# A change to a kernel

A Trainium2 kernel in Tile. Each change is traced through the code before it is run; then its result is given, and at the end why.

## The inputs

From the reference program:

~~~python
D_MODEL = 1024
BATCH = 1
SEQ = 256
DEPTH = 2
GRID_W = 64
CTX_LEN = 256
N_MIXERS = 2
N_A = (DEPTH + 1) // 2
N_B = DEPTH // 2
MLA_HEADS = 8
QK_NOPE = 128
QK_ROPE = 64
V_DIM = 128
QK_DIM = QK_NOPE + QK_ROPE
Q_LORA = 384
KV_LORA = 256
ROPE_THETA = 10000.0
Q_BLOCK = 128
GM_CHUNK = 128
GM_GROUPS = 8
GM_HALF = 2 * D_MODEL
GM_GROUP_DIM = GM_HALF // GM_GROUPS
FFN_HIDDEN = 4 * D_MODEL
N_MOD = 6
EPS = 1e-6
REL_BUCKETS = 32
REL_MAX_EXACT = 16
REL_MAX_DIST = 128
ATTN_HEADS = 8
GLA_HEADS = 4
GLA_DK = 64
GLA_DV = 128
GLA_RANK = 16
GLA_TAU = 16.0
GLA_CHUNK = 64
SWA_HEADS = ATTN_HEADS
SWA_KV_HEADS = 2
SWA_DH = 64
SWA_WINDOW = 128
MOBA_HEADS = ATTN_HEADS
MOBA_KV_HEADS = 2
MOBA_DH = 128
MOBA_BLOCK = 256
MOBA_TOPK = 3
MOBA_Q_CHUNK = 32
A_WIDTH = GLA_HEADS * GLA_DV
B_WIDTH = SWA_HEADS * SWA_DH
C_WIDTH = MOBA_HEADS * MOBA_DH
EVEN_WIDTH = A_WIDTH + B_WIDTH
EVEN_COLS = 2832
ODD_SPLITS = (C_WIDTH, MOBA_KV_HEADS * MOBA_DH, MOBA_KV_HEADS * MOBA_DH, C_WIDTH)
def setup_inputs(seed=0):
    out = dict(first_inputs(seed))
    for name, value in second_inputs(seed + 1).items():
        if name != "x":
            out[name + "_2"] = value
    return out
def setup_inputs(seed=0):
    import zlib
    import numpy as np
    out = dict(_drawn_inputs(seed))
    spreads = {}
    factors = {'ctx': 2.887,
     'norm_mix_g': 2.79,
     'mla_q_a_norm': 8.0,
     'mla_kv_a_norm': 8.0,
     'mla_q_norm': 8.0,
     'mla_k_norm': 8.0,
     'gm_ln_g': 4.91,
     'gm_ln_b': 8.0,
     'gm_bs': 4.926,
     'norm_gain_2': 3.822,
     'final_gain_2': 2.902,
     'rel_bias_2': 3.108,
     'gla_b_up_2': 3.451,
     'gla_norm_gain_2': 8.0,
     'swa_sinks_2': 8.0}
    for name, (base, spread) in spreads.items():
        noise = np.random.default_rng([zlib.crc32(name.encode()), seed]).standard_normal(out[name].shape)
        drawn = base * np.exp(spread * noise) if base else spread * noise
        out[name] = __import__('jax').numpy.asarray(drawn.astype(out[name].dtype))
    for name, factor in factors.items():
        out[name] = (out[name] * factor).astype(out[name].dtype)
    return out
~~~

## The kernel

This version passes the check below. Parts that the changes do not touch are left out, as marked.

~~~python
import math
from contextlib import ExitStack
import numpy as np
import concourse.bass as bass
import concourse.tile as tile
from concourse import mybir
from concourse._compat import with_exitstack
from concourse.masks import make_identity
F32 = mybir.dt.float32
F32R = mybir.dt.float32r
I32 = mybir.dt.int32
BF16 = mybir.dt.bfloat16
AF = mybir.ActivationFunctionType
ALU = mybir.AluOpType
AX = mybir.AxisListType
PSUM = bass.MemoryType.PSUM
DRAM = bass.MemoryType.DRAM
P = 128
D = 1024
S = 256
EPS = 1e-6
SLOT = 1024
N_RAW = 6
N_SPLIT = 6
AHEAD = 3
NB = 384
HOLD = 3
DRAIN = 3
SUMS = 1
ADA_PE = ((0, 2), (0, 4))
RS_MAGIC = -551520641.0
RS_A, RS_B, RS_C, RS_M = -2.668206250168118, 3.2009214969751634, -6.9879606582847655, 0.14064561923549743
class Stream:
    def __init__(self, nc, raw, hi, lo):
# ... lines 35 to 40 left out
        self.order = []
# ... lines 42 to 44 left out
        self.after = None
        self.behind = None
    def weight(self, ap, a, b):
        self.items.append(("w", ap, a, b))
        self.order.append(len(self.items) - 1)
    def action(self, ap, a, b, fn):
        self.items.append(("a", ap, a, b, fn))
    def raw_item(self, ap, a, b, fn):
        self.items.append(("a", ap, a, b, fn))
    def _dma(self):
        i = self.n_dma
        if i >= len(self.items):
            raise IndexError
        it = self.items[i]
        t = self.raw.tile([P, SLOT], F32, name="raw", tag="raw")
        v = t[:, :it[2] * it[3]].rearrange("p (a b) -> p a b", a=it[2])
        self.nc.sync.dma_start(out=v, in_=it[1])
        self.raws[i] = (t, v)
        self.n_dma += 1
    def _prep(self):
        with ExitStack() as es:
            if self.behind is not None:
                es.enter_context(self.behind[0].issue_after(self.behind[1]))
            self._prepare()
    def _prepare(self):
# ... lines 70 to 72 left out
        it = self.items[i]
        t, v = self.raws.pop(i)
        n = it[2] * it[3]
        if it[0] == "w":
            hi = self.hi.tile([P, SLOT], F32R, name="whi", tag="whi")
            lo = self.lo.tile([P, SLOT], F32R, name="wlo", tag="wlo")
# ... lines 79 to 89 left out
    def start(self):
        while self.n_dma < min(len(self.items), self.dma_limit, N_RAW):
            self._dma()
    def upto(self, i):
        while self.n_prep <= min(i, len(self.items) - 1):
            self._prep()
    def get(self, held=0):
        w = self.n_get
        self.n_get += 1
        i = self.order[w]
        first = self.order[w - held]
        last = min(w + self.ahead, len(self.order) - 1, w - held + N_SPLIT - 1)
        self.upto(i)
        self.upto(min(self.order[last], self.dma_limit - 1))
        return self.parts.pop(i)
@with_exitstack
def fused_kernel(ctx: ExitStack, tc: tile.TileContext, a, out):
    nc = tc.nc
    pe, act, dve, pool = nc.tensor, nc.scalar, nc.vector, nc.gpsimd
    const = ctx.enter_context(tc.tile_pool(name="const", bufs=1))
    keep = ctx.enter_context(tc.tile_pool(name="keep", bufs=1))
    rawp = ctx.enter_context(tc.tile_pool(name="rawp", bufs=N_RAW))
    hip = ctx.enter_context(tc.tile_pool(name="hip", bufs=N_SPLIT))
    lop = ctx.enter_context(tc.tile_pool(name="lop", bufs=N_SPLIT))
    sm = ctx.enter_context(tc.tile_pool(name="sm", bufs=2))
    accp = ctx.enter_context(tc.tile_pool(name="accp", bufs=3, space=PSUM))
    wkp = ctx.enter_context(tc.tile_pool(name="wkp", bufs=4, space=PSUM))
    stp = ctx.enter_context(tc.tile_pool(name="stp", bufs=1, space=PSUM))
    dram = ctx.enter_context(tc.tile_pool(name="dram", bufs=1, space=DRAM))
    def acc():
        return accp.tile([P, 512], F32, name="acc", tag="acc")
    def wk():
        return wkp.tile([P, 512], F32, name="wk", tag="wk")
    def small(n, name, dt=F32):
        return sm.tile([P, n], dt, name=name, tag=name)
    def mm(o, l, r, start, stop_):
        pe.matmul(o, l, r, start=start, stop=stop_)
    def mm3(o, l, r, start, stop_):
        mm(o, l[0], r[0], start, False)
        mm(o, l[0], r[1], False, False)
        mm(o, l[1], r[0], False, stop_)
    def split(src, hi, lo):
        act.activation(out=hi, in_=src, func=AF.Copy)
        dve.tensor_tensor(out=lo, in0=src, in1=hi.bitcast(F32), op=ALU.subtract)
    def stt(o, i0, sc, i1, op0, op1, **kw):
        return dve.scalar_tensor_tensor(out=o, in0=i0, scalar=sc, in1=i1, op0=op0, op1=op1, **kw)
    def tt(o, i0, i1, op):
        dve.tensor_tensor(out=o, in0=i0, in1=i1, op=op)
    def ts(o, i, s1, s2, op0, op1):
        dve.tensor_scalar(out=o, in0=i, scalar1=s1, scalar2=s2, op0=op0, op1=op1)
    def ts1(o, i, s1, op0):
        dve.tensor_scalar(out=o, in0=i, scalar1=s1, scalar2=None, op0=op0)
    def rsqrt(o, ss, n, inv, mul=1.0, pool_=None):
        pool_ = pool_ or sm
        v = pool_.tile([P, n], F32, name="rv", tag=f"rv{n > 16}")
        t = pool_.tile([P, n], F32, name="rt", tag=f"rt{n > 16}")
        y = pool_.tile([P, n], I32, name="ry", tag=f"ry{n > 16}")
# ... lines 147 to 150 left out
        def w():
            if n == 1:
                stt(t, yf, v, yf, ALU.mult, ALU.mult)
            else:
                tt(t, yf, yf, ALU.mult)
                tt(t, t, v, ALU.mult)
# ... lines 157 to 162 left out
        def op(o_, i, s1, s2=None, op0=ALU.add, op1=None):
            if s2 is None:
                pool.tensor_scalar(out=o_, in0=i, scalar1=s1, scalar2=None, op0=op0)
            else:
                pool.tensor_scalar(out=o_, in0=i, scalar1=s1, scalar2=s2, op0=op0, op1=op1)
        def mul_(o_, i, j):
            pool.tensor_tensor(out=o_, in0=i, in1=j, op=ALU.mult)
# ... lines 170 to 185 left out
    def gained_split(o, g, hi, lo):
        act.activation(out=hi, in_=o, func=AF.Copy, scale=g)
        stt(lo, o, g, hi.bitcast(F32), ALU.mult, ALU.subtract)
    def square_sum(src, dst, pool_=None):
        n = src.shape[-1]
        j = (pool_ or sm).tile([P, D if pool_ else NB], BF16, name="junk", tag="junk", bufs=1)
        act.activation(out=j[:, :n], in_=src, func=AF.Square, accum_out=dst)
    cc = const.tile([P, 8, 32], F32, name="cc")
    pool.memset(cc, 0.0)
    craw = const.tile([P, 2, 8], F32, name="craw")
    nc.sync.dma_start(out=craw[:, 0, :], in_=a["c"].rearrange("o (p j) -> p (o j)", j=8))
    nc.sync.dma_start(out=craw[:, 1, :], in_=a["c_ctx"].rearrange("(p j) -> p j", j=8))
    act.activation(out=cc[:, :, 0:2].rearrange("p j s -> p s j"), in_=craw, func=AF.Silu)
    ident = const.tile([P, P], F32, name="ident")
    make_identity(nc, ident)
    ones = const.tile([P, P], F32, name="ones")
    pool.memset(ones, 1.0)
    sel = const.tile([P, 32], F32, name="sel")
    dve.tensor_reduce(out=sel, in_=ident.rearrange("p (q r) -> p r q", q=4), axis=AX.X, op=ALU.add)
    xT = keep.tile([P, 8, S], F32, name="xT")
    VEC = [[("ada_b", 96), ("norm_mix_g", 16)],
# ... lines 207 to 210 left out
    def columns(i, pool_, eng):
        n = sum(g[1] for g in VEC[i])
        rows = pool_.tile([n, P], F32, name=f"rows{i}")
# ... lines 214 to 224 left out
        def finish():
            o = wk()
            pe.transpose(o[:, 0:n], rows, ident[0:n, 0:n])
            c = const.tile([P, n], F32, name=f"vcol{i}")
            act.activation(out=c, in_=o[:, 0:n], func=AF.Copy)
            r = 0
            for nm, cnt in VEC[i]:
                col[nm] = c[:, r:r + cnt]
                r += cnt
        return finish
    st = Stream(nc, rawp, hip, lop)
    def cols(w, k0, kn, c0, cn):
        return w[k0 * P:(k0 + kn) * P, c0:c0 + cn].rearrange("(k p) n -> p k n", p=P)
# ... lines 238 to 242 left out
    def ada_mac(i, chunk, j):
        def fn(v):
            if j == 0:
                t = keep.tile([P, D], F32, name="adaacc", tag="adaacc", bufs=2)
                ada_acc[i, chunk] = t
                ts1(t, v[:, 0, :], cc[:, 0, 0:1], ALU.mult)
            else:
                t = ada_acc[i, chunk]
                stt(t, v[:, 0, :], cc[:, j, 0:1], t, ALU.mult, ALU.add)
            if j == 7:
                ada_pending.append((i, chunk, st.n_prep))
        return fn
    def ada_pe(i, chunk, j):
        def fn(v):
            if j == 0:
                ada_acc[i, chunk] = bank()
            o = ada_acc[i, chunk]
            for q in range(4):
                mm(o[q * 32:(q + 1) * 32, 0:256], cc[:, j, :], v[:, 0, q * 256:(q + 1) * 256], j == 0, j == 7)
            if j == 7:
                m2 = sm.tile([P, S], F32, name="sqx", tag="sqx")
                act.activation(out=m2, in_=ada_acc.pop((i, chunk))[:, 0:256], func=AF.Copy)
                ada_summed.append((i, chunk, m2, st.n_prep))
        return fn
    def ada_after():
        if ada_summed and st.n_prep >= ada_summed[0][3] + DRAIN:
            ada_drain()
        if ada_pending and st.n_prep >= ada_pending[0][2] + 1:
            ada_sum()
    def ada_sum():
        i, chunk, _ = ada_pending.pop(0)
        t = ada_acc.pop((i, chunk))
        red = small(32, "red")
        for h in range(2):
            o = wk()
            dve.transpose(out=o, in_=t[:, h * 512:(h + 1) * 512])
            dve.tensor_reduce(out=red[:, h * 16:(h + 1) * 16], in_=o.rearrange("p (b r) -> p b r", r=32),
                              axis=AX.X, op=ALU.add)
        ada_summed.append((i, chunk, red, st.n_prep))
    def ada_drain():
        i, chunk, red, _ = ada_summed.pop(0)
        o = wk()
        if red.shape[-1] == S:
            for h in range(2):
                mm(o[:, h * 4:h * 4 + 4], red[:, h * P:(h + 1) * P], ident.rearrange("p (q r) -> p r q", q=4)[:, 0], True, True)
            o = o[:, 0:8].rearrange("p (h q) -> p q h", h=2)
        else:
            for m in range(4):
                mm(o[m * 32:(m + 1) * 32, 0:8], sel, red.rearrange("p (k m) -> p m k", m=4)[:, m], True, True)
            o = o[:, 0:8].rearrange("p (q h) -> p q h", h=2)
        c = const.tile([P, 8], F32, name=f"mod{i}_{chunk}")
        mod[i, chunk] = c
        two = lambda ap: ap.rearrange("p (q h) -> p q h", h=2)
        tt(two(c), o, two(ada_b[i][:, chunk * 8:chunk * 8 + 8]), ALU.add)
        if chunk in (1, 4):
            stt(c, c, 1.0, gmix[i] if chunk == 1 else gffn[i], ALU.add, ALU.mult)
    def ada_need(i, *chunks):
        while any((i, c) not in mod for c in chunks):
            if ada_summed:
                ada_drain()
            elif ada_pending:
                ada_sum()
            else:
                st.upto(st.n_prep)
    def ada_items(lst):
        r = []
        for i, chunk in lst:
            for j in range(8):
                r.append(("a", adw[i][:, j:j + 1, chunk * D:(chunk + 1) * D], 1, D,
                          (ada_pe if (i, chunk) in ADA_PE else ada_mac)(i, chunk, j)))
        return r
    def add(weights, extra=(), share=1.0):
        e = ada_items(extra)
        n, done = (len(weights) - 4) * share, 0
        for i, w in enumerate(weights):
            while done < len(e) and done * n <= (i - 4) * len(e):
                st.items.append(e[done])
                done += 1
            st.weight(*w)
        for x in e[done:]:
            st.items.append(x)
    def grid(w, rows, c0, c1, kt=4, cn=256):
        return [(cols(w, k, kt, c, cn), kt, cn) for c in range(c0, c1, cn) for k in range(0, rows // P, kt)]
    st.after = ada_after
# ... lines 327 to 334 left out
    add(grid(a["mla_wo"][0], D, 0, D), [(0, 4)], 0.5)
    w1 = grid(a["ffn_w1"][0], D, 0, 4096)
    add(w1[:6])
    st.action(a["gm_ws"][0].rearrange("g p q -> p g q"), 8, P, lambda v: gm_weights(v))
    add(w1[6:8])
    st.action(a["gm_bs"][0:1].rearrange("o g p -> o (g p)").to_broadcast([P, D]).unsqueeze(1), 1, D, lambda v: gm_bias(v))
    add(w1[8:], [(0, 5), (1, 0)])
    add(grid(a["ffn_w2"][0], 4096, 0, D), [(1, 1), (1, 2)], 0.7)
    w_ = [(cols(a["gm_w_in"][0], k, 2, 2048 + n * 512, 512), 2, 512) for n in range(4) for k in range(0, 8, 2)]
    wu = grid(a["gm_w_in"][0], D, 0, 2048)
    add(wu[:2] + w_ + wu[2:], [(1, 3)])
    add(grid(a["gm_w_out"][0], 2048, 0, D), [(1, 4)], 0.7)
    w1 = grid(a["ffn_w1"][1], D, 0, 4096)
    add(w1[:8])
    bscr = dram.tile([8, 2 * NB], F32, name="bscr")
    for i, off in enumerate((NB, P, 0)):
        src = bass.AP(tensor=bscr.tensor, offset=bscr.offset + off, ap=[[1, P], [2 * NB, 8], [1, P]])
        st.action(src, 8, P, lambda v, i=i: bias_tile(i, v))
    add(w1[8:], [(1, 5)])
    add(grid(a["ffn_w2"][1], 4096, 0, D))
    we, wd = a["w_in_even_2"][0], a["w_in_odd_2"][0]
    AV, AG, AD = (512, 352), (1216, 336), (864, 352)
    def nat(w, c0, cn):
        return [(cols(w, k, 2, c0, cn), 2, cn) for k in range(0, 8, 2)]
    def pair(w, c0):
        return grid(w, D, c0, c0 + 256)
    def halves(w, order):
        return [(cols(w, 2 * k, 2, c, 512), 2, 512) for c in (0, 512) for k in order]
    EV_ORDER, OD_ORDER = (2, 3, 0, 1), (0, 1, 2, 3)
# ... lines 364 to 369 left out
    add(halves(a["w_out_odd_2"][0], OD_ORDER))
    gm = {}
    def gm_weights(v):
        both = late.tile([P, 24, P], F32, name="mixing", tag="tables")
        wsT, gm["bias"] = both[:, 0:8], both[:, 8:24]
        gm["wsT"] = wsT
        for g4 in range(2):
            o = wk()
            for g in range(4):
                pe.transpose(o[:, g * P:(g + 1) * P], v[:, g4 * 4 + g, :], ident)
            w = wsT[:, g4 * 4:g4 * 4 + 4].rearrange("p g q -> p (g q)")
            act.activation(out=w, in_=o, func=AF.Copy)
    def gm_bias(v):
        b = gm["bias"]
        for c in range(16):
            g = c // 2
            if c % 8 == 0:
                o = wk()
                mm(o, ones, gm["wsT"][:, g:g + 4].rearrange("p g q -> p (g q)"), True, True)
            stt(b[:, c], o[:, g % 4 * P:(g % 4 + 1) * P], col["gm_ln_b"][:, c:c + 1],
                v[:, 0, g * P:(g + 1) * P], ALU.mult, ALU.add)
    def bias_tile(i, v):
        if i == 0:
            gm["btile"] = late.tile([P, 24, P], F32, name="btile", tag="tables").rearrange("p (i h) k -> p i h k", i=3)
        for h4 in range(2):
            o = wk()
            mm(o, gm["flip"], v[:, h4 * 4:h4 * 4 + 4].rearrange("p h k -> p (h k)"), True, True)
            act.activation(out=gm["btile"][:, i, h4 * 4:h4 * 4 + 4].rearrange("p h k -> p (h k)"), in_=o, func=AF.Copy)
    def bias_rows(fp):
        rel = late.tile([33, 8], F32, name="rel")
        pool.memset(rel, -1e30)
        pool.dma_start(out=rel[0:32, :], in_=a["rel_bias_2"])
        gm["flip"] = late.tile([P, P], F32, name="flip")
        pool.dma_start(out=gm["flip"], in_=a["flip"])
        for i in range(2):
            tab = fp.tile([P, 512], F32, name="relu", tag="relu")[0:33, 0:NB]
            pool.dma_start(out=tab, in_=a["buckets"][:, i * NB:(i + 1) * NB])
            o = wk()
            mm(o[0:8, 0:NB], rel, tab, True, True)
            brow = fp.tile([P, 512], F32, name="sq", tag="sq")[0:8, 0:NB]
            act.activation(out=brow, in_=o[0:8, 0:NB], func=AF.Copy)
            pool.dma_start(out=bscr[:, i * NB:(i + 1) * NB], in_=brow)
    def square_parts(k, xk, nstat):
        n = nstat["sums"]
        if k == 0:
            nstat["sum"] = sm.tile([P, S], F32, name="sqa", tag="sqa", bufs=1)
        sq = nstat["sum"] if k == 0 else sm.tile([P, S], F32, name="sqx", tag="sqx")
# ... lines 417 to 422 left out
        def sums():
            o = nstat["bank"]
            for t in range(2):
                c = t * n + k - 8 + n
                mm(o[:, c:c + 1], sq[:, t * P:(t + 1) * P], ones[:, 0:1], True, True)
        return sums
    def finish_tile(k, ps, g, nstat):
        xk = xT[:, k, :]
        if g is not None:
            stt(xk, ps, g[:, k:k + 1], xk, ALU.mult, ALU.add)
        else:
            tt(xk, xk, ps, ALU.add)
        return square_parts(k, xk, nstat)
    def bank():
        return stp.tile([P, 512], F32, name="stat", tag="stat")
    def new_stat(sums=SUMS):
        return {"bank": bank(), "sums": sums}
    def out_proj(kt, rhs, finish):
        later = []
        for j in range(4):
            y = [acc(), acc()]
            for b in range(kt // 4):
                w = st.get()
                for i in range(2):
                    c = slice(i * P, (i + 1) * P)
# ... lines 448 to 457 left out
    def out_halves(order, rhs, finish):
        later = []
        for j in range(2):
            y = [acc(), acc(), acc(), wk()]
            for n, kp in enumerate(order):
                w = st.get()
                for i in range(4):
                    c = slice(i * P, (i + 1) * P)
                    for k in range(2):
                        mm3(y[i][:, 0:S], (w[0][:, k, c], w[1][:, k, c]), rhs(2 * kp + k), n == 0 and k == 0,
                            n == 3 and k == 1)
                while later:
                    later.pop(0)()
# ... lines 471 to 475 left out
    def token_rsqrt(rc, stat):
        n = stat["sums"]
        s_ = stat["bank"][:, 0:2 * n]
        if n > 1:
            s_ = small(2, "ssx")
            dve.tensor_reduce(out=s_, in_=stat["bank"][:, 0:2 * n].rearrange("p (t k) -> p t k", t=2), axis=AX.X,
                              op=ALU.add)
        rsqrt(rc, s_, 2, 1.0 / D)
    def spread(o, rc):
        diag = [sm.tile([P, P], F32, name=f"diag{t}", tag=f"diag{t}", bufs=1) for t in range(2)]
        for t in range(2):
            ts1(diag[t], ident, rc[:, t:t + 1], ALU.mult)
        for t in range(2):
            mm(o[:, t * P:(t + 1) * P], ones, diag[t], True, True)
    def modulated(stat, scale, shift, hT, dst, func):
        sh = shift.unsqueeze(2).to_broadcast([P, 8, 2])
        act.activation(out=hT[0][:, :, S:S + 2], in_=sh, func=AF.Copy)
        tt(hT[1][:, :, S:S + 2], sh, hT[0][:, :, S:S + 2].bitcast(F32), ALU.subtract)
        for k in range(8):
            gained_split(xT[:, k, :], scale[:, k:k + 1], hT[0][:, k, 0:S], hT[1][:, k, 0:S])
        st.ahead = 2
        ws = [st.get(), st.get(1)]
        st.ahead = AHEAD
        rb = stat["bank"][:, S:2 * S]
        with tc.manual_schedule(engines={mybir.EngineType.DVE}):
            rc = small(2, "rstd2")
            token_rsqrt(rc, stat)
            spread(rb, rc)
            rbs = sm.tile([P, S], F32, name="rstd", tag="rstd", bufs=1)
        o = [acc(), acc()]
        for k in range(8):
            w = ws[k // 4]
            for i in range(2):
                c = slice(i * P, (i + 1) * P)
                mm3(o[i][:, 0:S + 2], (w[0][:, k % 4, c], w[1][:, k % 4, c]), (hT[0][:, k, 0:S + 2], hT[1][:, k, 0:S + 2]),
                    k == 0, k == 7)
        with tc.manual_schedule(engines={mybir.EngineType.DVE}):
            ts_, end = {}, None
            for k in range(9):
                if k < 8:
                    t = ts_[k] = sm.tile([P, S], F32, name="modt", tag="modt")
                    stt(t, xT[:, k, :], scale[:, k:k + 1], rb, ALU.mult, ALU.mult)
                    act.activation(out=hT[0][:, k, 0:S], in_=t, func=AF.Identity, bias=shift[:, k:k + 1])
                if k == 0:
                    act.activation(out=rbs, in_=rb, func=AF.Copy)
                if k > 0:
                    q = k - 1
                    done = stt(hT[1][:, q, 0:S], ts_.pop(q), shift[:, q:q + 1], hT[0][:, q, 0:S].bitcast(F32), ALU.add,
                        ALU.subtract)
                    end = done if k == HOLD else end
                if k == 2:
                    cb = small(2, "cb")
                    for i in range(2):
                        dve.tensor_copy(out=cb[:, i:i + 1], in_=o[i][:, S:S + 1])
                        tt(dst[:, i], o[i][:, 0:S], rbs, ALU.mult)
        st.behind = (tc, end.ins if hasattr(end, "ins") else end)
        for i in range(2):
            act.activation(out=dst[:, i], in_=dst[:, i], func=func, bias=cb[:, i:i + 1])
    def transposed_pair(rhs, bank=wk):
        ws = [st.get(), st.get(1)]
        o = bank()
        for i in range(2):
            c = slice(i * P, (i + 1) * P)
            for k in range(8):
                w = ws[k // 4]
                mm3(o[:, i * S:(i + 1) * S], (w[0][:, k % 4, c], w[1][:, k % 4, c]), (rhs[0][:, k, 0:S], rhs[1][:, k, 0:S]),
                    k == 0, k == 7)
        return o
    with ExitStack() as es:
        m1 = es.enter_context(tc.tile_pool(name="m1", bufs=1))
        cqT = [m1.tile([P, 3, S], F32R, name=f"cqT{i}") for i in range(2)]
        ckT = [m1.tile([P, 2, 512], F32R, name=f"ckT{i}") for i in range(2)]
        kpe = m1.tile([P, 4, 64], F32, name="kpe")
        sspe = m1.tile([P, 4], F32, name="sspe")
        rk = m1.tile([P, 4], F32, name="rk")
        rq = m1.tile([P, 2], F32, name="rq")
        rq2 = m1.tile([P, 2], F32, name="rq2")
        ropeq = [m1.tile([P, 2, 64], F32, name=f"ropeq{i}") for i in range(2)]
        qk1 = m1.tile([P, 1], F32, name="qk1")
        def rope(dst, src, tab, t, heads, rot):
            b = lambda ap, n: ap.unsqueeze(1).to_broadcast([P, heads] + n)
            g = lambda ap: ap.rearrange("p h (g f e) -> p h g f e", g=2, f=2)
            tg = tab[1][:, t, :].rearrange("p (g f e) -> p g f e", g=2, f=2)
            for f in range(2):
                tt(g(rot)[:, :, :, f], g(src)[:, :, :, 1 - f], b(tg[:, :, f], [2, 16]), ALU.mult)
            tt(dst, src, b(tab[0][:, t, :], [64]), ALU.mult)
            tt(dst, dst, rot, ALU.add)
        with ExitStack() as e0:
            m0 = e0.enter_context(tc.tile_pool(name="m0", bufs=1))
            vec = [columns(0, m0, nc.sync), columns(1, m0, pool)]
            xc = m0.tile([P, 4, D], F32, name="xc")
            adr = {}
            def ada_dma(k):
                adr[k] = m0.tile([P, 8, 2, P], F32, name="adr", tag="adr", bufs=4)
                for chunk in range(2):
                    nc.sync.dma_start(out=adr[k][:, :, chunk], in_=adw[0][:, :, chunk * D + k * P:chunk * D + (k + 1) * P])
# ... lines 572 to 575 left out
            cosn = m0.tile([P, 2, 64], F32, name="cosn")
            sinn = m0.tile([P, 2, 64], F32, name="sinn")
            gpe = m0.tile([P, 2, 64], F32, name="gpe")
            ropek = [m0.tile([P, 2, 64], F32, name=f"ropek{i}") for i in range(2)]
# ... lines 580 to 588 left out
            kva = [acc(), acc(), acc(), stp.tile([P, 512], F32, name="stat", tag="stat")]
            mcs, hcs, cps = {}, {}, {}
            cT = m0.tile([P, 8, S], F32, name="cT")
            hx = [m0.tile([P, 8, S], F32R, name=f"hx{i}") for i in range(2)]
            rr = m0.tile([P, 4], F32, name="rr")
            ss4 = m0.tile([P, 4], F32, name="ss4")
            rb = m0.tile([P, 512], F32, name="rb")
            def col_sum(k):
                w = adr.pop(k)
                o = wk()
                for j in range(8):
                    q = slice(j % 4 * 32, j % 4 * 32 + 32)
                    mm(o[q, 0:S], cc[:, j, :], w[:, j].rearrange("p c n -> p (c n)"), j < 4, j >= 4)
                if k + 4 < 8:
                    ada_dma(k + 4)
                cps[k] = o
            def col_copy(k):
                m2 = m0.tile([P, S], F32, name="m2", tag="m2", bufs=2)
                act.activation(out=m2, in_=cps[k][:, 0:S], func=AF.Copy)
                cps[k] = m2
            def col_turn(k):
                m2 = cps[k]
                o = cps[k] = wk()
                for chunk in range(2):
                    mm(o[:, chunk * 2:chunk * 2 + 2], m2[:, chunk * P:(chunk + 1) * P], sel[:, 0:2], True, True)
            def col_end(k):
                o = cps.pop(k)
                mc = m0.tile([P, 4], F32, name="mc", tag="mc", bufs=3)
                ts1(mc[:, 0:2], o[:, 0:2], ada_b[0][:, k:k + 1], ALU.add)
                ts(mc[:, 2:4], o[:, 2:4], ada_b[0][:, 8 + k:9 + k], 1.0, ALU.add, ALU.add)
                ts1(mc[:, 2:4], mc[:, 2:4], gmix[0][:, k:k + 1], ALU.mult)
                mcs[k] = mc
            def mod_h(k):
                mc = mcs.pop(k)
                hc = [m0.tile([P, S], F32R, name=f"hc{i}", tag=f"hc{i}", bufs=2) for i in range(2)]
                dst = ((xT, (hx[0][:, k, :], hx[1][:, k, :])), (cT, hc))
                tmp = [sm.tile([P, S], F32, name="modt", tag="modt") for _ in range(2)]
                for s_, (src, _) in enumerate(dst):
                    stt(tmp[s_], src[:, k, :], mc[:, 2 + s_:3 + s_], rb[:, s_ * S:(s_ + 1) * S], ALU.mult, ALU.mult)
                for s_, (_, (hi, lo)) in enumerate(dst):
                    act.activation(out=hi, in_=tmp[s_], func=AF.Identity, bias=mc[:, s_:s_ + 1])
                for s_, (_, (hi, lo)) in enumerate(dst):
                    stt(lo, tmp[s_], mc[:, s_:s_ + 1], hi.bitcast(F32), ALU.add, ALU.subtract)
                hcs[k] = hc
            def kv_down(k, wkv, side):
                for t4 in (2 * side, 2 * side + 1):
                    tok = slice(t4 % 2 * P, (t4 % 2 + 1) * P)
                    hk = [hcs[k][i][:, tok] if side else hx[i][:, k, tok] for i in range(2)]
                    mm3(kva[t4][:, 0:320], hk, (wkv[0][:, k % 2, :], wkv[1][:, k % 2, :]), k == 0, k == 7)
            with tc.manual_schedule(engines={mybir.EngineType.PE, mybir.EngineType.DVE, mybir.EngineType.Activation}):
# ... lines 639 to 655 left out
                diag = [m0.tile([P, P], F32, name="diag", tag="diag", bufs=4) for _ in range(4)]
# ... lines 657 to 702 left out
            ssk = m0.tile([P, 4], F32, name="ssk")
            ckn = xc[:, :, 0:256]
            rot = m0.tile([P, 1, 64], F32, name="rot")
# ... lines 706 to 730 left out
            ssq = m0.tile([P, 2], F32, name="ssq")
# ... lines 732 to 742 left out
        m2p = es.enter_context(tc.tile_pool(name="m2p", bufs=2))
        m3p = es.enter_context(tc.tile_pool(name="m3p", bufs=1))
        qn = [m3p.tile([P, 8, S], F32R, name=f"qn{i}") for i in range(2)]
        qp = [m3p.tile([P, 4, S], F32R, name=f"qp{i}") for i in range(2)]
        rqh = m3p.tile([P, 4, 2, 2], F32, name="rqh")
        kv = {}
        def proj_q(p):
            wa, wb = st.get(), st.get(1)
            q = m2p.tile([P, 2, 2, 192], F32, name="q", tag="q")
            ss = small(4, "ssqh")
            for t in range(2):
                ps = acc()
                tok = slice(t * P, (t + 1) * P)
                for k in range(3):
                    w = (wa[0][:, k], wa[1][:, k]) if k < 2 else (wb[0][:, 0], wb[1][:, 0])
                    mm3(ps[:, 0:384], (cqT[0][:, k, tok], cqT[1][:, k, tok]), w, k == 0, k == 2)
                act.activation(out=q[:, t].rearrange("p h d -> p (h d)"), in_=ps[:, 0:384], func=AF.Copy)
                for h in range(2):
                    square_sum(ps[:, h * 192:(h + 1) * 192], ss[:, t * 2 + h:t * 2 + h + 1])
            qr = m2p.tile([P, 2, 2, 64], F32, name="qr", tag="qr", bufs=1)
            rot = m2p.tile([P, 2, 64], F32, name="rotq", tag="rotq", bufs=1)
# ... lines 764 to 775 left out
            r = rqh[:, p]
            pool.tensor_tensor(out=ssv, in0=ssv, in1=rq2.unsqueeze(2).to_broadcast([P, 2, 2]), op=ALU.mult)
            rsqrt_pool(r.rearrange("p t h -> p (t h)"), ss, 4, 1.0 / 192, mul=192.0 ** -0.5)
            pool.tensor_tensor(out=r, in0=r, in1=rq.unsqueeze(2).to_broadcast([P, 2, 2]), op=ALU.mult)
        def proj_kv(p, part):
            if part == 0:
                kv[p] = {"w": st.get(), "n": m2p.tile([P, 4, 2, 2, P], F32, name="kvn", tag="kvn"),
# ... lines 783 to 785 left out
            for t4 in (2 * part, 2 * part + 1):
                ps = acc()
                tok = slice(t4 * P, (t4 + 1) * P)
                for k in range(2):
                    mm3(ps, (ckT[0][:, k, tok], ckT[1][:, k, tok]), (w[0][:, k], w[1][:, k]), k == 0, k == 1)
                act.activation(out=n[:, t4].rearrange("p h s d -> p (h s d)"), in_=ps, func=AF.Copy,
                               scale=rk[:, t4:t4 + 1])
                for h in range(2):
# ... lines 794 to 797 left out
            s3 = ss.rearrange("p (t h) -> p t h", t=4)
            pool.tensor_tensor(out=s3, in0=s3, in1=sspe.unsqueeze(2).to_broadcast([P, 4, 2]), op=ALU.add)
            rsqrt_pool(r, ss, 8, 1.0 / 192)
            r3 = r.rearrange("p (t h) -> p t h", t=4).unsqueeze(3)
            kr = d["kr"] = m2p.tile([P, 4, 2, 64], F32, name="kr", tag="kr")
# ... lines 803 to 806 left out
        def trans_k(p):
            d = kv[p]
            for i in range(2):
                d["kn", i] = m2p.tile([P, 2, 512], F32R, name=f"kn{i}", tag=f"kn{i}")
                d["kp", i] = m2p.tile([P, 512], F32R, name=f"kp{i}", tag=f"kp{i}")
# ... lines 812 to 822 left out
        def a_scores(u):
            h, t = units[u]
            d, hh = kv[h // 2], h % 2
            o = wk()
            tok = slice(t * P, (t + 1) * P)
            r = slice(hh * 64, hh * 64 + 64)
            mm3(o, (qn[0][:, h, tok], qn[1][:, h, tok]), (d["kn", 0][:, hh], d["kn", 1][:, hh]), True, False)
            mm3(o, (qp[0][r, h // 2, tok], qp[1][r, h // 2, tok]), (d["kp", 0][r], d["kp", 1][r]), False, True)
            S_ps[u] = o
        def a_softmax(u):
# ... lines 833 to 835 left out
            r = rqh[:, h // 2, t, h % 2:h % 2 + 1]
            dve.tensor_reduce(out=nm, in_=o, axis=AX.X, op=ALU.max, negate=True)
            tt(nm, nm, r, ALU.mult)
            e = m2p.tile([P, 512], F32, name="pr", tag="pr", bufs=3)
# ... lines 840 to 844 left out
        def a_trans(u):
            e = P_sb.pop(u)
            h, t = units[u]
            o = wk()
            for j in range(4):
                pe.transpose(o[:, j * P:(j + 1) * P], e[:, j * P:(j + 1) * P], ident)
            if t == 0:
                PT[h] = m2p.tile([P, 4, S], F32, name="pT", tag="pT")
            tok = slice(t * P, (t + 1) * P)
            act.activation(out=PT[h][:, :, tok], in_=o.rearrange("p (k q) -> p k q", k=4), func=AF.Copy)
        def a_out(h):
            d, hh = kv[h // 2], h % 2
            pt = PT.pop(h)
            o = acc()
            for j in range(4):
                mm(o[:, 0:S], d["n"][:, j, hh, 1], pt[:, j], j == 0, j == 3)
            split(o[:, 0:S], qn[0][:, h], qn[1][:, h])
        proj_kv(0, 0)
# ... lines 863 to 870 left out
        st.ahead = 0
        for u in range(16):
            p, i = u // 4, u % 4
            if u % 2 == 0 and u > 0:
                a_out(u // 2 - 1)
            if p + 1 < 4:
# ... lines 877 to 886 left out
        st.ahead = AHEAD
        a_out(7)
        ada_need(0, 2)
        stat = new_stat()
        out_proj(8, lambda k: (qn[0][:, k], qn[1][:, k]), lambda k, ps: finish_tile(k, ps, mod[0, 2], stat))
    late = ctx.enter_context(tc.tile_pool(name="late", bufs=1))
    def new_hT():
        return [late.tile([P, 8, S + 4], F32R, name=f"hT{i}", tag=f"hT{i}") for i in range(2)]
    def ffn(i, stat):
        hT = new_hT()
        ada_need(i, 3, 4)
        with ExitStack() as es:
            fp = es.enter_context(tc.tile_pool(name=f"ffn{i}", bufs=2))
            f1 = es.enter_context(tc.tile_pool(name=f"ffnh{i}", bufs=1))
            if i == 0:
                bias_rows(fp)
            hid = [f1.tile([P, 32, S], F32R, name=f"hid{j}") for j in range(2)]
            first = fp.tile([P, 512], F32, name="relu", tag="relu")
            modulated(stat, mod[i, 4], mod[i, 3], hT, first.rearrange("p (j t) -> p j t", j=2), AF.Relu)
            for g in range(16):
                r = fp.tile([P, 512], F32, name="relu", tag="relu") if g else first
                q = fp.tile([P, 512], F32, name="sq", tag="sq")
                hh = hid[0][:, 2 * g:2 * g + 2].rearrange("p h t -> p (h t)")
                hl = hid[1][:, 2 * g:2 * g + 2].rearrange("p h t -> p (h t)")
# ... lines 911 to 916 left out
            stat = new_stat()
            out_proj(32, lambda k: (hid[0][:, k], hid[1][:, k]), lambda k, ps: finish_tile(k, ps, mod[i, 5], stat))
        return stat
    stat = ffn(0, stat)
    hT = new_hT()
    ada_need(1, 0, 1)
    with ExitStack() as es:
        gp = es.enter_context(tc.tile_pool(name="gp", bufs=2))
        g1 = es.enter_context(tc.tile_pool(name="g1", bufs=1))
        v = g1.tile([P, 2, 2048], F32, name="v")
        wsT, biasT = gm["wsT"], gm["bias"]
        ug = [g1.tile([P, 16, S], F32R, name=f"ug{i}") for i in range(2)]
        stats = [g1.tile([P, 4, 6], F32, name=f"stats{t}") for t in range(2)]
        u0 = g1.tile([P, 2, S], F32, name="u0")
        modulated(stat, mod[1, 1], mod[1, 0], hT, u0, AF.Gelu)
        for n in range(4):
            cs = slice(n * 512, (n + 1) * 512)
            ps = [acc(), acc()]
            ws_ = [st.get(i) for i in range(4)]
            for t in range(2):
                tok = slice(t * P, (t + 1) * P)
# ... lines 938 to 954 left out
        for n in range(8):
            if n:
                o = transposed_pair(hT)
                u = gp.tile([P, 2, S], F32, name="u", tag="u", bufs=3)
# ... lines 959 to 962 left out
            tmp = gp.tile([P, 2, S], F32, name="mixed", tag="mixed")
            for i in range(2):
                c = 2 * n + i
                for t in range(2):
                    mm(m[:, i * S + t * P:i * S + (t + 1) * P], v[:, t, c * P:(c + 1) * P], wsT[:, n, :], True, True)
                stt(tmp[:, i, :].rearrange("p (t q) -> p t q", t=2),
                    m[:, i * S:(i + 1) * S].rearrange("p (t q) -> p t q", t=2), lng[:, c:c + 1],
# ... lines 970 to 973 left out
        stat = new_stat()
        out_proj(16, lambda k: (ug[0][:, k], ug[1][:, k]), lambda k, ps: finish_tile(k, ps, mod[1, 2], stat))
    stat = ffn(1, stat)
    def head_scores(q, k, own_first):
        o = wk()
        if own_first:
            mm(o[:, 0:P], q[:, P:S], k[:, P:S], True, True)
            mm(o[:, P:S], q[:, P:S], k[:, 0:P], True, True)
        else:
            mm(o[:, 0:S], q[:, P:S], k, True, True)
        mm(o[:, S:NB], q[:, 0:P], k[:, 0:P], True, True)
        return o
    def head_softmax(o, h, own_first, scale, pool_, sink=None):
        s = pool_.tile([P, NB], F32, name="hs", tag="hs", bufs=3)
        i0 = 1 if own_first else 0
        two = lambda ap: ap.rearrange("p (i k) -> p i k", i=2)
        stt(two(s[:, 0:S]), two(o[:, 0:S]), scale[:, 1:2], gm["btile"][:, i0:i0 + 2, h], ALU.mult, ALU.add)
        stt(s[:, S:NB], o[:, S:NB], scale[:, 0:1], gm["btile"][:, 1, h], ALU.mult, ALU.add)
        nm = small(2, "nm2")
        su = small(2, "su2")
        rng = (slice(S, NB), slice(0, S))
        for t in range(2):
            dve.tensor_reduce(out=nm[:, t:t + 1], in_=s[:, rng[t]], axis=AX.X, op=ALU.max, negate=True)
        if sink is not None:
            ts1(nm, nm, sink[1], ALU.min)
# ... lines 999 to 1010 left out
    def head_trans(s, own_first, pool_):
        o = wk()
        for j, src in enumerate((2, 1, 0) if own_first else (2, 0, 1)):
            pe.transpose(o[:, j * P:(j + 1) * P], s[:, src * P:(src + 1) * P], ident)
        pt = pool_.tile([P, NB], F32, name="hpt", tag="hpt", bufs=3)
        act.activation(out=pt, in_=o[:, 0:NB], func=AF.Copy)
        return pt
    def head_out(o, v0, v1, pt):
        mm(o, v0, pt[:, 0:S], True, False)
        mm(o[:, P:S], v1, pt[:, S:NB], False, True)
    def pipeline(first, second):
        held = {}
        def step(h):
            if h > 0:
                pt = held.pop(h - 1)
                pt = second[0](pt)
            if h < 8:
                held[h] = first(h)
            if h > 0:
                second[1](h - 1, pt)
        return step
    def gained(gain):
        hT = new_hT()
        for k in range(8):
            t = sm.tile([P, S], F32, name="modt", tag="modt")
            ts1(t, xT[:, k, :], gain[:, k:k + 1], ALU.mult)
            split(t, hT[0][:, k, 0:S], hT[1][:, k, 0:S])
        return hT
    def factors(stat, pool_, scale):
        rc, rs, rh = [pool_.tile([P, 2], F32, name=n) for n in ("rc", "rs", "rh")]
        token_rsqrt(rc, stat)
        ts1(rs, rc, scale, ALU.mult)
        ts1(rh, rc, 0.5, ALU.mult)
        return rc, rs, rh
    def along(rc, pool_):
        o = wk()
        spread(o[:, 0:S], rc)
        rb = [pool_.tile([P, S], F32, name=f"rb{i}") for i in range(2)]
        for i in range(2):
            act.activation(out=rb[i], in_=o[:, 0:S], func=AF.Copy, scale=(1.0, 0.5)[i])
        return [r.unsqueeze(1).to_broadcast([P, 2, S]) for r in rb]
    def natural(hT, cn, kb, evac):
        ws_ = [st.get(i) for i in range(8 // kb)]
        ps = [acc(), acc()]
        for t in range(2):
            tok = slice(t * P, (t + 1) * P)
            for kk in range(8):
                w = ws_[kk // kb]
                mm3(ps[t][:, 0:cn], (hT[0][:, kk, tok], hT[1][:, kk, tok]), (w[0][:, kk % kb], w[1][:, kk % kb]),
                    kk == 0, kk == 7)
            evac(t, ps[t])
    def gate_pair(hT, g, rbh, pool_):
        o = transposed_pair(hT, acc)
        x = pool_.tile([P, 2, S], F32, name="halfx", tag="halfx", bufs=1)
        tt(x, o.rearrange("p (h t) -> p h t", h=2), rbh, ALU.mult)
        act.activation(out=g, in_=x, func=AF.Tanh)
        stt(g, g, 1.0, x, ALU.add, ALU.mult)
    with ExitStack() as es:
        ep = es.enter_context(tc.tile_pool(name="ep", bufs=1))
        e2 = es.enter_context(tc.tile_pool(name="e2", bufs=2))
        U = ep.tile([P, P], F32, name="U")
        V = ep.tile([P, P], F32, name="V")
        M = ep.tile([P, P], F32, name="M")
# ... lines 1074 to 1076 left out
        wup = ep.tile([17, 256], F32, name="wup")
        pool.dma_start(out=wup[0:16, :], in_=a["gla_w_up_2"][0])
        pool.dma_start(out=wup[16:17, :], in_=a["gla_b_up_2"])
        sink = ep.tile([P, 8], F32, name="sink")
        pool.dma_start(out=sink, in_=a["swa_sinks_2"].to_broadcast([P, 8]))
        nsink = ep.tile([P, 8], F32, name="nsink")
        ts1(nsink, sink, -1.0, ALU.mult)
        adT = ep.tile([32, S], F32, name="adT")
        pool.memset(adT, 1.0)
        attT = [ep.tile([P, 4, P], F32, name=f"attT{i}") for i in range(2)]
        for par in range(2):
            pool.memset(attT[par], 0.0)
        cT = [ep.tile([P, 8, S], F32R, name=f"cT{i}") for i in range(2)]
        rc, rs, rh = factors(stat, ep, 0.125)
        hT = gained(g2[0])
        av = ep.tile([P, 2, 512], F32, name="av")
        adn = ep.tile([P, 2, 16], F32, name="adn")
        ag = ep.tile([P, 2, 512], F32, name="ag")
        kn = ep.tile([P, 2, 256], F32, name="knat")
        kbv = ep.tile([P, 2, 256], F32, name="kbv")
        def ev(dst, lo_, src):
            def fn(t, ps):
                act.activation(out=dst[:, t, lo_:lo_ + src.stop - src.start], in_=ps[:, src], func=AF.Copy,
                               scale=rc[:, t:t + 1])
            return fn
        def ev_gate(lo_, src):
            def fn(t, ps):
                g = ag[:, t, lo_:lo_ + src.stop - src.start]
                act.activation(out=g, in_=ps[:, src], func=AF.Tanh, scale=rh[:, t:t + 1])
                stt(g, g, 1.0, ps[:, src], ALU.add, ALU.mult)
            return fn
        def ev_ad(t, ps):
            ev(adn, 0, slice(160, 176))(t, ps)
            ev(av, 352, slice(0, 160))(t, ps)
            ev_gate(0, slice(176, 352))(t, ps)
# ... lines 1112 to 1120 left out
        la = ep.tile([P, 3, 256], F32, name="la", tag="la")[:, 0:2]
        laf = la.rearrange("p t d -> p (t d)")
        kd = ep.tile([P, 2, 256], F32, name="kd")
# ... lines 1124 to 1130 left out
        bqT = ep.tile([P, 4, S], F32, name="bqT")
        bgT = ep.tile([P, 4, S], F32, name="bgT")
        def queries(i):
            o = transposed_pair(hT, acc)
            act.activation(out=bqT[:, 2 * i:2 * i + 2].rearrange("p h t -> p (h t)"), in_=o, func=AF.Copy)
        queries(0)
        kdup = ep.tile([P, 2, 2, P], F32, name="kdup", tag="kdup")
        bkT = ep.tile([P, 2, S], F32, name="bkT")
# ... lines 1139 to 1149 left out
        def head_a(h):
            r = slice((h % 2) * 64, (h % 2) * 64 + 64)
            s_ = head_scores(bqT[r, h // 2, :], bkT[r, h // 4, :], False)
            return head_softmax(s_, h, False, rs, e2, (sink[:, h:h + 1], nsink[:, h:h + 1]))
        def head_b(h, pt):
            if h % 2 == 0:
                ops[h // 2] = bank()
            o = ops[h // 2]
            r = slice((h % 2) * 64, (h % 2) * 64 + 64)
            g = h // 4
            head_out(o[r, 0:S], bv[:, 0, g * 64:(g + 1) * 64], bv[:, 1, g * 64:(g + 1) * 64], pt)
            if h % 2 == 1:
                tmp = sm.tile([P, S], F32, name="modt", tag="modt")
                tt(tmp, o[:, 0:S], bgT[:, h // 2, :], ALU.mult)
                split(tmp, cT[0][:, 4 + h // 2], cT[1][:, 4 + h // 2])
        step = pipeline(head_a, (lambda s_: head_trans(s_, False, e2), head_b))
# ... lines 1166 to 1174 left out
        eb = ep.tile([P, 2, S], F32, name="eb")
        ebr = ep.tile([P, 2, S], F32, name="ebr")
        enb = ep.tile([P, 512], F32, name="enb")
# ... lines 1178 to 1188 left out
        ke = ep.tile([P, 2, S], F32, name="ke", tag="kdup")
# ... lines 1190 to 1215 left out
        stt_ = ep.tile([P, 3, 256], F32, name="state", tag="la").rearrange("p n (r e) -> p n r e", r=2)
# ... lines 1217 to 1228 left out
        oa = ep.tile([P, 2, 4, P], F32, name="oa")
        ra = ep.tile([P, 8], F32, name="ra")
# ... lines 1231 to 1266 left out
    with ExitStack() as es:
        op_ = es.enter_context(tc.tile_pool(name="op", bufs=1))
        o2 = es.enter_context(tc.tile_pool(name="o2", bufs=2))
        rc, rs, rh = factors(stat, op_, 128.0 ** -0.5)
        hT = gained(g2[1])
        cv = op_.tile([P, 2, 256], F32, name="cv")
        ckT2 = op_.tile([P, 2, S], F32, name="ckT2")
        cqT2 = op_.tile([P, 8, S], F32, name="cqT2")
        cgT = op_.tile([P, 8, S], F32, name="cgT")
        cT = [op_.tile([P, 8, S], F32R, name=f"dT{i}") for i in range(2)]
        def head_a(h):
            s_ = head_scores(cqT2[:, h, :], ckT2[:, h // 4, :], True)
            return head_softmax(s_, h, True, rs, o2)
        def head_b(h, pt):
            o = wk()
            g = h // 4
            head_out(o[:, 0:S], cv[:, 0, g * P:(g + 1) * P], cv[:, 1, g * P:(g + 1) * P], pt)
            tmp = sm.tile([P, S], F32, name="modt", tag="modt")
            tt(tmp, o[:, 0:S], cgT[:, h, :], ALU.mult)
            split(tmp, cT[0][:, h], cT[1][:, h])
        step = pipeline(head_a, (lambda s_: head_trans(s_, True, o2), head_b))
        def ev_cv(t, ps):
            act.activation(out=cv[:, t, :], in_=ps[:, 0:256], func=AF.Copy, scale=rc[:, t:t + 1])
# ... lines 1290 to 1303 left out
        def last(k, ps):
# ... lines 1305 to 1307 left out
            xg = op_.tile([P, S], F32, name="xg", tag="xg", bufs=4)
            ts1(xg, xk, fg[:, k:k + 1], ALU.mult)
            def fn():
                if sums:
                    sums()
                for t in range(2):
                    if k % 4 == 0:
                        xn[t, k // 4] = wk()
                    pe.transpose(xn[t, k // 4][:, k % 4 * P:(k % 4 + 1) * P], xg[:, t * P:(t + 1) * P], ident)
                    if k == 3:
                        dve.tensor_copy(out=outn[:, t, 0:512], in_=xn[t, 0])
            return fn
        outn = op_.tile([P, 2, D], F32, name="outn")
# ... lines 1321 to 1351 left out
_INS = ['x', 'c', 'ctx', 'c_ctx', 'ada_w', 'ada_b', 'norm_mix_g', 'norm_ffn_g', 'mla_wq_a', 'mla_q_a_norm', 'mla_wq_b',
# ... lines 1353 to 1356 left out
_OUTS = [((1, 256, 1024), 'float32')]
def kernel(**inputs):
# ... lines 1359 to 1364 left out
    for name, v in given.items():
        arrays[f"in_{name}_dram"] = v
        args[name] = nc.dram_tensor(f"in_{name}_dram", v.shape, mybir.dt.from_np(v.dtype), kind="ExternalInput").ap()
    out = nc.dram_tensor("out_0_dram", _OUTS[0][0], F32, kind="ExternalOutput").ap()
# ... lines 1369 to 1373 left out
~~~

## The check

Each version is built for the chip and then run in the instruction-level simulator with its race detector on. The run must end, and the outputs must be finite and agree with the reference within bounds. A version can fail by a data race, a semaphore race, a deadlock, NaN or inf, wrong values, a read of memory that it has not written, or a refusal by the build. The simulator fills memory that was never written with NaN and refuses most reads of bytes that still belong to an earlier tile. Tile gives a tile its slot at its first write; tiles of one tag take their slots in the order in which the code first writes them, while other ready work may be reordered; a deadlock over slots is found when the kernel is built.

## Change 1, to the kernel above

~~~diff
--- before.py
+++ after.py
@@ -348,7 +348,7 @@
     add(w1[:8])
     bscr = dram.tile([8, 2 * NB], F32, name="bscr")
     for i, off in enumerate((NB, P, 0)):
-        src = bass.AP(tensor=bscr.tensor, offset=bscr.offset + off, ap=[[1, P], [2 * NB, 8], [1, P]])
+        src = bass.AP(tensor=bscr.tensor, offset=bscr.offset + off + P - 1, ap=[[-1, P], [2 * NB, 8], [1, P]])
         st.action(src, 8, P, lambda v, i=i: bias_tile(i, v))
     add(w1[8:], [(1, 5)])
     add(grid(a["ffn_w2"][1], 4096, 0, D))
~~~

### Trace

1. One hunk. The source access pattern of the three `bias_tile` loads changes: offset `off` becomes `off + P - 1` (off + 127), and the dim 0 step changes from +1 to −1. It touches the DRAM tile `bscr` [8, 768] as source, the `raw` slots as destination (view [128, 8, 128]), and through `bias_tile` the `wk` banks and `gm["btile"]`. Shapes, tags, queues and instruction counts stay the same.

2. Addresses read, with `NB` = 384, row pitch `2 * NB` = 768, 6144 elements in all.
Old: element (p, h, k) is `bscr[h, off + p + k]`.
New: element (p, h, k) is `bscr[h, off + 127 − p + k]`.
- i=0, off=384: p=0 reads columns 511..638; p=64 reads 447..574; p=127 reads 384..511.
- i=1, off=128: p=0 reads 255..382; p=127 reads 128..255.
- i=2, off=0: p=0 reads 127..254; p=127 reads 0..127.
Is anything out of bounds? The lowest flat index is 0 (i=2, p=127, h=0, k=0). The highest is 7·768 + 638 = 6014, below 6144. Both limits equal the old ones, so the read stays inside the tile.

3. Who writes these bytes? `pool.dma_start(out=bscr[:, i * NB:(i + 1) * NB], in_=brow)` for i = 0, 1 covers columns 0..767 of all 8 rows. `bias_rows(fp)` runs in `ffn(0, ...)`. The three items stand after `w1 = grid(a["ffn_w1"][1], ...)` and `add(w1[:8])`, dozens of items later, and `_dma` runs only a few `raw` slots ahead (`N_RAW` = 6). The reads are therefore traced after the writes. The set of columns read per item is off..off+254, as before, so no unwritten byte is added.

4. Is the read ordered after the write? The writes go out on the GpSimd queue, the reads on `nc.sync`. The Trainium skill, "DMA: Bandwidth & Descriptors", states that only the completion semaphore orders a DMA after an earlier one. Tile derives that wait from the tensor `bscr.tensor`, which the hunk keeps. Item 0 depends on the second write (columns 384..767), items 1 and 2 on the first (0..383). A tracker that took the offset as the lowest address would see 511 upward, 255 upward and 127 upward; each range still overlaps the write it needs. The dependency survives under either reading.

5. What does the consumer do with the rows?
`mm(o, gm["flip"], v[:, h4 * 4:h4 * 4 + 4]..., True, True)` gives o[m, n] = Σ_p flip[p, m] · v[p, n]. The hunk leaves this matmul in place. The contents of `a["flip"]` come from lines that are left out (`_tables`, `kernel`). The finding does not depend on them: new v[p] equals old v[127 − p], and the same fixed matrix is applied to both. With an anti-identity, old btile[m, i, h, k] = `bscr[h, off + 127 − m + k]`, a function of k − m, which a relative position bias has to be. The new value is `bscr[h, off + m + k]`, a function of k + m. For i=1, m=0, k=0: old column 255, new column 128. For m=127, k=0: old 128, new 255. The reversal is now applied twice, and query row m receives the bias and mask of row 127 − m.

6. Does the difference reach the output? `head_softmax` adds `gm["btile"][:, i0:i0 + 2, h]` and `gm["btile"][:, 1, h]` to the scores of all 8 heads in both attention layers. `rel` holds `rel_bias_2` in rows 0..31 and −1e30 in row 32, so the table carries the mask too. In tile 1, column 255 corresponds to k = m. One side of it is masked in the passing version; now the boundary lies at k + m = 127. Token 0 sees up to 128 keys instead of 1, token 127 sees 1 instead of 128. These errors are of the order of the attention output itself.

7. NaN or inf? The flip matmul multiplies −1e30 by 0 or 1, which is finite. Each new bias row is some old row, so every query keeps an unmasked key in its own tile (column 255: k = 127 − m). The rows of tiles 0 and 2 are reversed in the same way as tile 1. The row maximum is thus an ordinary score and the sum is at least 1 or includes the sink. The rest of `head_softmax` is left out. The values remain finite.

8. Is a step of −1 on dim 0 of a DRAM source legal for the `nc.sync` DMA? The partition rules in the DMA page concern the SBUF side, and the SBUF view `v` is unchanged. The last dim is still `[1, P]`, a 512-byte run; 128·8 runs over 16 engines is 64 each, far below 65,535. On a negative DRAM step the Trainium skill does not say. This stays open. The presence of a `flip` input and a PE matmul spent on exactly this reversal is a hint that the direct backward step is not accepted by the build, since it would have made both unnecessary. A hint is not a printed rule.

9. Weighing. No race, deadlock, unwritten read or NaN was found. The double reversal of step 5 is certain on every schedule once the kernel runs, so a pass is close to excluded. A refusal of the negative partition-aligned step would be met earlier, at build, but it rests on builder behaviour that no printed line shows. The certain fault ranks above the possible one: the version is expected to end with finite outputs that miss the reference, with a build refusal as the main alternative.

Verdict before the run: it gives wrong values (chance of passing: 2 in 100).

### Result

The version was refused by the build.

~~~text
ValueError: I-6507: neuron-cc cannot compile the DMA traced at kernel.py:61. Its source access pattern on bscr_100 is [[-1, 128], [768, 8], [1, 128]] ([step, count] in elements, after Bass reshaped it to match the other side), starting at element 511. Dim 0 has a step of -1, and only a later dim may step backwards through DRAM. Issue one DMA for each step of dim 0, or copy in forward order and reorder afterwards (a matmul with a flipped identity reverses the partitions of finite values).
  line 1371, in kernel: r = _run(nc, [arrays], core_ids=[0])
~~~

## Trying a fix

The message rejects the source on bscr: `[[-1, 128], [768, 8], [1, 128]]`, starting at element 511. That is item i=0: `off + P - 1` = 384 + 127, with the changed dim 0 running back over 128 rows. Step 8 left this open; dim 0 may not step backwards through DRAM, a later dim may. The SBUF side needs partitions in dim 0, so swapping dims in this load is no cure. A DRAM to DRAM copy can put the 8 heads first and the -1 step second; the stream then loads forward. One such copy per item replaces 128 single-row DMAs. The repair must also cure the double reversal of step 5: `bias_tile` has to copy the already reversed rows instead of multiplying by `gm["flip"]`.

~~~diff
--- before.py
+++ after.py
@@ -348,6 +348,7 @@
     add(w1[:8])
     bscr = dram.tile([8, 2 * NB], F32, name="bscr")
+    brev = dram.tile([24, P, P], F32, name="brev")
     for i, off in enumerate((NB, P, 0)):
-        src = bass.AP(tensor=bscr.tensor, offset=bscr.offset + off + P - 1, ap=[[-1, P], [2 * NB, 8], [1, P]])
+        src = brev[i * 8:(i + 1) * 8, :, :].rearrange("h p k -> p h k")
         st.action(src, 8, P, lambda v, i=i: bias_tile(i, v))
     add(w1[8:], [(1, 5)])
@@ -392,8 +393,5 @@
         if i == 0:
             gm["btile"] = late.tile([P, 24, P], F32, name="btile", tag="tables").rearrange("p (i h) k -> p i h k", i=3)
-        for h4 in range(2):
-            o = wk()
-            mm(o, gm["flip"], v[:, h4 * 4:h4 * 4 + 4].rearrange("p h k -> p (h k)"), True, True)
-            act.activation(out=gm["btile"][:, i, h4 * 4:h4 * 4 + 4].rearrange("p h k -> p (h k)"), in_=o, func=AF.Copy)
+        act.activation(out=gm["btile"][:, i], in_=v, func=AF.Copy)
     def bias_rows(fp):
         rel = late.tile([33, 8], F32, name="rel")
@@ -410,4 +408,7 @@
             act.activation(out=brow, in_=o[0:8, 0:NB], func=AF.Copy)
             pool.dma_start(out=bscr[:, i * NB:(i + 1) * NB], in_=brow)
+        for i, off in enumerate((NB, P, 0)):
+            src = bass.AP(tensor=bscr.tensor, offset=bscr.offset + off + P - 1, ap=[[2 * NB, 8], [-1, P], [1, P]])
+            pool.dma_start(out=brev[i * 8:(i + 1) * 8, :, :], in_=src)
     def square_parts(k, xk, nstat):
         n = nstat["sums"]
~~~

Dim 0 of the new copy steps by +768 and the -1 stands in dim 1, which the message allows. Row p of `brev` holds columns off + 127 - p + k, the values the flip matmul produced before the change, so a plain copy fills `btile`. The copies follow both writes of `bscr` and precede the stream loads. New risks are dependency tracking over a negative step and a refusal of the three-dimensional DRAM tile; both seem small. The flip load stays, unused in the printed lines. Chance of passing: 84 in 100.

The patched version passed the check.

The run confirms that the -1 step builds in dim 1 of a DRAM to DRAM copy and that `bias_tile` gives right values without the flip matmul; the patched version was not run on a chip. It cures the fault. That `a["flip"]` reverses rows was guessed from left-out lines, and the pass bears it out. Given up is the direct backward load: `brev` and three copies are added. The `gm["flip"]` load is now unused in the printed lines.

## Why change 1 failed

The deciding rule comes from the build's message: dim 0 of a DRAM source may not step backwards, while a later dim may. The addresses are in bounds; the form of the pattern is what is refused. Before the change the rows were read forward, with `ap=[[1, P], [2 * NB, 8], [1, P]]`, and `mm(o, gm["flip"], ...)` reversed them on chip.

The double reversal of step 5 was not run by itself, since the patch removed the refusal and the matmul together. Its rule is that one reversal must remain. The patched version reverses only in its DMA, the kernel before the change only in the matmul, and both give right values.

On a chip. The build refuses this version, so no program exists and nothing reaches a chip.

The trace in hindsight. Step 8 reached the place, asked whether a step of −1 on dim 0 is legal, and left it: "This stays open." Step 9 went wrong in the ranking: "The certain fault ranks above the possible one". The double reversal was certain only on condition that the kernel builds, and that condition was unchecked. The build comes first, so the open question had to be settled before the two outcomes could be ranked.

The printed code carried evidence that step 8 set aside with "A hint is not a printed rule": the kernel loads an input `a["flip"]` and spends matmuls in `bias_tile` on a reversal that a backward dim 0 would have made unnecessary. The −1 step was also the only new kind of operand in the diff.

The address counts of step 2 hold. Step 5 treated the anti-identity as an assumption; the pass of the patched version, which copies reversed rows without the matmul, supports it. The mask effects of steps 6 and 7 were not run.

To carry over. When a change gives a hand-built DMA access pattern on DRAM a negative step, check which dim carries it once the pattern has been reshaped to match the other side: the build refuses a backward dim 0, while here it accepted a backward dim 1 with a contiguous last dim and a fixed offset. A value error needs the kernel to run, so an open question about build legality has to be settled before that error is called the certain outcome.
